# A change to a kernel

A Trainium2 kernel in raw Bass. Each change is traced through the code before it is run; then its result is given, and at the end why.

## The inputs

From the reference program:

~~~python
D_MODEL = 1024
BATCH = 1
SEQ = 512
DEPTH = 1
DEC_BATCH = 1
DEC_SEQ = 32
PAST_LEN = 256
CHUNK = 64
EPS = 1e-6
NEG = -1e30
N_HEADS_A = 16
N_KV_A = 4
GROUP_A = N_HEADS_A // N_KV_A
HEAD_DIM_A = D_MODEL // N_HEADS_A
WINDOW = 128
WIN_CHUNKS = WINDOW // CHUNK
BAND = (WIN_CHUNKS + 1) * CHUNK
N_HEADS_B = 4
DV_B = D_MODEL // N_HEADS_B
DK_B = DV_B // 2
GATE_RANK = 16
GATE_TAU = 16.0
GLA_BLOCK = 16
D_FF = (((8 * D_MODEL + 2) // 3 + 255) // 256) * 256
WA_Q = N_HEADS_A * HEAD_DIM_A
WA_KV = N_KV_A * HEAD_DIM_A
WB_K = N_HEADS_B * DK_B
WB_V = N_HEADS_B * DV_B
SPLIT_SIZES = (WA_Q, WA_KV, WA_KV, WB_K, WB_K, WB_V, WB_V, GATE_RANK, D_MODEL, D_MODEL)
SPLIT_POINTS = tuple(int(v) for v in np.cumsum(SPLIT_SIZES)[:-1])
P_IN = int(sum(SPLIT_SIZES))
kernel_name = "hybrid_swa_sink_gla_stream_step"
_drawn_inputs = setup_inputs
def setup_inputs(seed: int = 0) -> dict:
    key = jax.random.key(seed)
    ks = jax.random.split(key, 20)
    nrm = lambda k, shape, s: jax.random.normal(k, shape, jnp.float32) * s
    L = min(WINDOW, PAST_LEN)
    return {
        "x_prompt": nrm(ks[0], (BATCH, SEQ, D_MODEL), 1.0),
        "x_sample": nrm(ks[1], (DEC_BATCH, DEC_SEQ, D_MODEL), 1.0),
        "cache_swa_k": nrm(ks[2], (DEPTH, DEC_BATCH, L, N_KV_A, HEAD_DIM_A), 1.0),
        "cache_swa_v": nrm(ks[3], (DEPTH, DEC_BATCH, L, N_KV_A, HEAD_DIM_A), 1.0),
        "state_gla": nrm(ks[4], (DEPTH, DEC_BATCH, N_HEADS_B, DK_B, DV_B), 0.5),
        "w_in": nrm(ks[5], (DEPTH, D_MODEL, P_IN), D_MODEL ** -0.5),
        "w_a2": nrm(ks[6], (DEPTH, GATE_RANK, WB_K), GATE_RANK ** -0.5),
        "b_a": nrm(ks[7], (DEPTH, WB_K), 0.1),
        "g_q": 1.0 + nrm(ks[8], (DEPTH, HEAD_DIM_A), 0.02),
        "g_k": 1.0 + nrm(ks[9], (DEPTH, HEAD_DIM_A), 0.02),
        "sinks": nrm(ks[10], (DEPTH, N_HEADS_A), 0.5),
        "g_ob": 1.0 + nrm(ks[11], (DEPTH, DV_B), 0.02),
        "w_out": nrm(ks[12], (DEPTH, D_MODEL, D_MODEL), D_MODEL ** -0.5),
        "g_mix": 1.0 + nrm(ks[13], (DEPTH, D_MODEL), 0.02),
        "g_ffn": 1.0 + nrm(ks[14], (DEPTH, D_MODEL), 0.02),
        "w_gate": nrm(ks[15], (DEPTH, D_MODEL, D_FF), D_MODEL ** -0.5),
        "w_up": nrm(ks[16], (DEPTH, D_MODEL, D_FF), D_MODEL ** -0.5),
        "w_down": nrm(ks[17], (DEPTH, D_FF, D_MODEL), D_FF ** -0.5),
    }
def setup_inputs(seed=0):
    import zlib
    import numpy as np
    out = dict(_drawn_inputs(seed))
    spreads = {}
    factors = {'g_q': 40.533, 'sinks': 200.0, 'g_ob': 8.0, 'g_ffn': 4.048}
    for name, (base, spread) in spreads.items():
        noise = np.random.default_rng([zlib.crc32(name.encode()), seed]).standard_normal(out[name].shape)
        drawn = base * np.exp(spread * noise) if base else spread * noise
        out[name] = __import__('jax').numpy.asarray(drawn.astype(out[name].dtype))
    for name, factor in factors.items():
        out[name] = (out[name] * factor).astype(out[name].dtype)
    return out
~~~

## The kernel

This version passes the check below. Parts that the changes do not touch are left out, as marked.

~~~python
from contextlib import ExitStack
import numpy as np
import concourse.bass as bass
from concourse import mybir
F32 = mybir.dt.float32
F32R = mybir.dt.float32r
I32 = mybir.dt.int32
ALU = mybir.AluOpType
ACT = mybir.ActivationFunctionType
P = 128
D = 1024
SEQ = 512
DEC = 32
T = SEQ + DEC
TH = T // 2
KC = D // P
# ... lines 17 to 20 left out
HEADS_B, DK, DV = 4, 128, 256
# ... lines 22 to 28 left out
RING = 4
AHEAD = RING - 1
LN_EXP, EXP_TANH = "natural_log_exp_and_others", "exp_and_others"
TOK = [(j * P, P) for j in range(SEQ // P)] + [(SEQ, DEC)]
NJ = len(TOK)
SJ = NJ - 1
ROWS_ACT, ROWS_DVE = (0, 2, 4), (1, 3)
SCALE_ACT, SCALE_DVE = (0, 2), (1, 3, 4)
def input_tiles():
# ... lines 38 to 41 left out
    tiles += [("kA", i, [(O_KA + i * P, P)]) for i in range(2)]
    tiles += [("vA", i, [(O_VA + i * P, P)]) for i in range(2)]
    tiles += [("qA", 4 * u + i, [(O_QA + (8 * u + i) * HD, HD), (O_QA + (8 * u + 4 + i) * HD, HD)])
              for u in range(2) for i in range(4)]
    tiles += [("ga", i, [(O_GA + i * P, P)]) for i in range(KC)]
# ... lines 47 to 49 left out
IN_TILES = input_tiles()
N_IN = len(IN_TILES)
TILE_OF = {(kind, i): n for n, (kind, i, _) in enumerate(IN_TILES)}
OUT0 = N_IN
FF_GROUPS = [8, 8, 6]
GU0, DN0 = [], []
_n = OUT0 + KC
# ... lines 57 to 62 left out
USES = [2 if kind in ("vB", "vA", "kA", "qA") else 1 for kind, _, _ in IN_TILES]
# ... lines 64 to 66 left out
    return FF_GROUPS[-1] if n >= DN0[-1] else KC
def uses_before(n):
    return sum(USES[m] for m in range(n % 2, n, 2))
UNITS = [(g, j, par) for g in range(KV_A) for j in range(NJ) for par in range(2)]
NU = len(UNITS)
NB = 4
LAG_T, LAG_V = 3, 4
# ... lines 74 to 79 stand in the diff
def gate_tile(h):
    return 1 + h // 2
GLA_INPUTS = [4 * h + (4 if h else 3) for h in range(HEADS_B)]
GLA_FINISH = [n + (2 if h == HEADS_B - 1 else 1) for h, n in enumerate(GLA_INPUTS)]
def norm_order():
    order = []
    for n in range(N_IN + 1):
        if n >= 1 and IN_TILES[n - 1][0] in ("kA", "qA"):
            order.append(("post", n - 1))
        order += [("gla", h) for h in range(HEADS_B) if n == gla_tile(h, 3)]
    return order
NORMS = norm_order()
def unit_shape(u):
    g, j, par = UNITS[u]
    heads = (4 * g + par, 4 * g + 2 + par)
    lo = P if j == 0 else 0
    hi = P + DEC if j == SJ else 2 * P
    return g, j, par, heads, TOK[j][1], lo, hi
def mixer_program(nc, x_prompt, x_sample, cache_k, cache_v, state, w_in, w_a2, b_a, g_q, g_k, sinks,
                  g_ob, w_out, g_mix, g_ffn, w_gate, w_up, w_down,
                  y_prompt, y_sample, nk_p, nv_p, ns_p, nk_s, nv_s, ns_s):
    with ExitStack() as ctx:
        def sem(name):
            return ctx.enter_context(nc.semaphore(name))
        def tensor(where, name, shape, dt=F32):
            return where.enter_context(nc.sbuf_tensor(name, shape, dt))
        h_hi = tensor(ctx, "h_hi", [P, KC, T], F32R)
        h_lo = tensor(ctx, "h_lo", [P, KC, T], F32R)
        wraw, w_lo = [], []
        for r in range(RING):
            slot = ExitStack()
            wraw.append(tensor(slot, f"wraw{r}", [P, KC, P]))
            slot.close()
# ... lines 113 to 117 left out
        param = tensor(ctx, "param", [P, 24])
        eps = tensor(ctx, "eps", [P, 1])
        one = tensor(ctx, "one", [P, 1])
        sinkb = tensor(ctx, "sinkb", [P, HEADS_A])
        dist = tensor(ctx, "dist", [P, 2 * P])
        sq = tensor(ctx, "sq", [P, 2, T])
        rs = tensor(ctx, "rs", [P, T])
        rt = tensor(ctx, "rt", [P, T])
        rv = tensor(ctx, "rv", [P, T])
# ... lines 127 to 134 stand in the diff
        kout = tensor(mix, "kout", [P, 2, 2 * P])
        gla = ExitStack()
        Sin = tensor(gla, "Sin", [P, HEADS_B, DV])
        wa2 = tensor(gla, "wa2", [RANK, HEADS_B * DK])
        prow = tensor(gla, "prow", [24, P])
        srow = tensor(gla, "srow", [1, HEADS_A])
        kc_tok = tensor(gla, "kc_tok", [P, KV_A * HD])
        cmask = tensor(gla, "cmask", [P, P])
        reset = tensor(gla, "reset", [P, NJ, P + 1])
        lab = tensor(gla, "lab", [P, NJ, P + 1])
        a1T = tensor(gla, "a1T", [RANK, T])
        CB = tensor(gla, "CB", [P, HEADS_B, NJ, P + 1])
        dec = tensor(gla, "dec", [P, 2, NJ])
        att = tensor(gla, "att", [P, NJ, P])
        kot = tensor(gla, "kot", [P, NJ, P])
        S = tensor(gla, "S", [P, 3, DV])
# ... lines 151 to 154 left out
        x32 = tensor(gla, "x32", [P, SEQ])
        x64 = tensor(gla, "x64", [P, SEQ])
        tA = tensor(gla, "tA", [P, NJ * P])
        tB = tensor(gla, "tB", [P, NJ * P])
        tC = tensor(gla, "tC", [P, NJ * P])
        vB = tensor(gla, "vB", [P, 2, NJ, DV])
        Ssmp = tensor(gla, "Ssmp", [P, 2, DV])
        Sfin = tensor(gla, "Sfin", [P, 2, DV])
# ... lines 163 to 169 stand in the diff
        th = tensor(att_mem, "th", [P, 2, T])
        rbu = tensor(att_mem, "rbu", [P, T])
        mx = tensor(att_mem, "mx", [P, NB, 2])
        nm = tensor(att_mem, "nm", [P, NB, 2])
        sd = tensor(att_mem, "sd", [P, NB, 2])
        es = tensor(att_mem, "es", [P, NB, 2])
# ... lines 176 to 181 stand in the diff
        e_lo = tensor(early, "e_lo", [P, EARLY, T], F32R)
        early.close()
        rows = ExitStack()
        ffn_work = ExitStack()
        tensor(rows, "gap_gaT", [P, KC, T])
        x2T = tensor(rows, "x2T", [P, KC, T])
        xtok = tensor(rows, "xtok", [P, NJ, D])
        xTi = tensor(rows, "xTi", [P, 2, T])
        x2g = tensor(rows, "x2g", [P, 2, T])
        rows.close()
# ... lines 192 to 196 left out
        ytok = tensor(ffn_work, "ytok", [P, 2, NJ, P])
        ffn_work.close()
        mix.close()
        f_mem = ExitStack()
        f_hi = tensor(f_mem, "f_hi", [P, KC, T], F32R)
        f_lo = tensor(f_mem, "f_lo", [P, KC, T], F32R)
        f_mem.close()
        G = [ctx.enter_context(nc.psum_tensor(f"G{s}", [P, 2 * 512], F32)) for s in range(2)]
        X = [ctx.enter_context(nc.psum_tensor(f"X{s}", [P, 2 * 512], F32)) for s in range(2)]
        XB = [X[b // 2][:, 512 * (b % 2):512 * (b % 2) + 512] for b in range(4)]
        TURNED = [X[0], X[1], G[1]]
# ... lines 208 to 211 left out
        wload = [sem(f"wload{r}") for r in range(RING)]
        w_split = sem("w_split")
        pool_step = sem("pool_step")
        gemm_done = sem("gemm_done")
        set_free = [sem("set_free0"), sem("set_free1")]
        post_done = sem("post_done")
        in_x = [sem(f"in_x{j}") for j in range(NJ)]
# ... lines 219 to 236 left out
        norm_done = sem("norm_done")
# ... lines 238 to 246 left out
        gla_masked = sem("gla_masked")
        gla_kot = sem("gla_kot")
        gla_upd = sem("gla_upd")
        gla_state = sem("gla_state")
        gla_out = sem("gla_out")
        gla_sq = sem("gla_sq")
# ... lines 253 to 260 stand in the diff
        smax_ok = sem("smax_ok")
        exp_ok = sem("exp_ok")
        prob_ok = sem("prob_ok")
        pt_done = sem("pt_done")
        pt_copied = sem("pt_copied")
        pv_done = sem("pv_done")
        oa_ok = sem("oa_ok")
# ... lines 268 to 290 left out
        def _(sp):
            def load_rows(js):
                for j in js:
                    t0, nt = TOK[j]
                    src = x_sample[0] if j == SJ else x_prompt[0, t0:t0 + nt, :]
                    sp.dma_start(xtok[0:nt, j, :], src).then_inc(in_x[j], 16)
            load_rows(range(NJ))
            def twice(g):
                return g.unsqueeze(1).broadcast_to([1, 2, HD])
            for dst, src in [
# ... lines 301 to 304 left out
                    (prow[G_Q:G_Q + 1, :].rearrange("r (a n) -> r a n", a=2), twice(g_q)),
                    (prow[G_K:G_K + 1, :].rearrange("r (a n) -> r a n", a=2), twice(g_k)),
                    (srow[:, :], sinks)]:
                sp.dma_start(dst, src).then_inc(in_small, 16)
            for n, (_kind, _i, runs) in enumerate(IN_TILES):
                if n == 1:
                    sp.wait_ge(in_small, 16 * N_SMALL)
                    sp.wait_ge(in_x[SJ], 16)
                if n >= RING:
                    sp.wait_ge(gemm_done, n - RING + 1)
                at = 0
                for col, width in runs:
                    src = w_in[0, :, col:col + width].rearrange("(k p) n -> p k n", p=P)
                    sp.dma_start(wraw[n % RING][:, :, at:at + width], src).then_inc(
                        wload[n % RING], 32 // len(runs))
                    at += width
                if n == RING - 1:
                    for dst, src in [(wa2[:, :], w_a2[0]),
                                     (kc_tok[:, :], cache_k[0, 0].rearrange("t h d -> t (h d)")),
                                     (vc[:, :], cache_v[0, 0].rearrange("t h d -> t (h d)")),
                                     (Sin[:, :, :], state[0, 0].rearrange("h k v -> k h v"))]:
                        sp.dma_start(dst, src).then_inc(in_caches, 16)
            def stream(n0, turns, source, kc=KC):
                with sp.Fori(0, turns) as i:
                    for t in range(RING):
                        sp.wait_ge(gemm_done, i * RING + (n0 + t - RING + 1))
                        slot = (n0 + t) % RING
# ... lines 332 to 340 stand in the diff
                stream(GU0[g], 2 * m // RING, lambda i, t: block_of(
                    (w_gate, w_up)[t % 2], 0, KC, i * (2 * P) + (f0 + t // 2) * P))
                stream(DN0[g], KC // RING, lambda i, t: block_of(
                    w_down, f0 * P, m, i * (RING * P) + t * P), kc=m)
                f0 += m
        @block.gpsimd
        def _(pool):
# ... lines 348 to 360 left out
            def low_part(slot, kc=KC):
                pool.tensor_tensor(w_lo[slot][:, 0:kc, :], wraw[slot][:, 0:kc, :],
                                   w_hi[:, slot, 0:kc, :].bitcast(F32), ALU.subtract).then_inc(w_split, 1)
# ... lines 364 to 374 left out
        def _(pe):
            def chunk(slot, ps, kc, last, b_hi, b_lo):
                for b in range(2):
                    cols = slice(b * TH, (b + 1) * TH)
                    o = ps[:, 512 * b:512 * b + TH]
                    pe.matmul(o, w_hi[:, slot, kc, :], b_hi[:, kc, cols], start=(kc == 0), stop=False)
                    pe.matmul(o, w_hi[:, slot, kc, :], b_lo[:, kc, cols], start=False, stop=False)
                    mm = pe.matmul(o, w_lo[slot][:, kc, :], b_hi[:, kc, cols], start=False, stop=(kc == last))
                return mm
# ... lines 384 to 388 left out
            def turn_input(c):
# ... lines 390 to 394 left out
                for j, (t0, nt) in enumerate(TOK):
                    mm = pe.transpose(TURNED[c % 3][:, t0:t0 + nt], xtok[0:nt, j, c * P:(c + 1) * P],
                                      ident[0:nt, 0:nt])
                mm.then_inc(x_turned, 1)
            for c in range(3):
                turn_input(c)
            def gate_logits(h):
# ... lines 402 to 406 left out
                for b in range(2):
                    mm = pe.matmul(X[h % 2][:, 512 * b:512 * b + TH], wa2[:, h * DK:(h + 1) * DK],
                                   a1T[:, b * TH:(b + 1) * TH], start=True, stop=True)
                mm.then_inc(z_done, 1)
            def second_use(n):
                ps = G[n % 2]
                pe.wait_ge(set_free[n % 2], uses_before(n) + 1)
                if IN_TILES[n][0] in ("vB", "vA"):
                    for j, (t0, nt) in enumerate(TOK):
                        mm = pe.transpose(ps[0:nt, j * P:(j + 1) * P], raw[:, n % 2, t0:t0 + nt], ident[:, :])
                else:
                    for b in range(2):
                        mm = pe.matmul(ps[:, 512 * b:512 * b + TH], head_ones[:, :],
                                       sq[:, n % 2, b * TH:(b + 1) * TH], start=True, stop=True)
                mm.then_inc(post_done, 1)
            def gla_scores(h):
# ... lines 423 to 426 left out
                for c in range(NJ - 1):
# ... lines 428 to 434 left out
                    pe.transpose(XB[3][:, k], kT[:, h % 2, k], ident[:, :])
                s = slice(SEQ, T)
                pe.matmul(XB[2][0:DEC, 0:DEC], kL[:, s], qL[:, s], start=True, stop=True)
                pe.transpose(XB[2][0:DEC, P:2 * P], kT[:, h % 2, s], ident[:, :]).then_inc(gla_att, 1)
            def gla_updates(h):
                pe.wait_ge(gla_masked, h + 1)
                pe.wait_ge(gla_kot, h + 1)
                for f in range(2):
                    n = TILE_OF["vB", 2 * h + f]
                    pe.wait_ge(set_free[n % 2], uses_before(n) + 2)
                for c in range(NJ - 1):
                    pe.matmul(XB[c // 2][:, (c % 2) * DV:(c % 2 + 1) * DV], kot[:, c, :],
                              vB[:, h % 2, c, :], start=True, stop=True)
                pe.matmul(XB[3][:, 0:DV], kot[0:DEC, SJ, :], vB[0:DEC, h % 2, SJ, :],
                          start=True, stop=True).then_inc(gla_upd, 1)
            def gla_outputs(h):
                pe.wait_ge(gla_state, h + 1)
                for f in range(2):
                    v = slice(f * P, (f + 1) * P)
                    for c in range(NJ - 1):
                        k = slice(c * P, (c + 1) * P)
                        pe.matmul(XB[2 + f][:, k], vB[:, h % 2, c, v], att[:, c, :], start=True, stop=(c == 0))
                        if c >= 1:
                            pe.matmul(XB[2 + f][:, k], S[:, c - 1, v], qT[:, h % 2, k], start=False, stop=True)
                    pe.matmul(XB[f][:, 0:DEC], vB[0:DEC, h % 2, SJ, v], att[0:DEC, SJ, 0:DEC],
                              start=True, stop=False)
                    mm = pe.matmul(XB[f][:, 0:DEC], Sin[:, h, v], qT[:, h % 2, SEQ:T], start=False, stop=True)
                mm.then_inc(gla_out, 1)
            def gla_squares(h):
                pe.wait_ge(gla_sum, h + 1)
                for b in range(2):
                    mm = pe.matmul(X[0][:, 512 * b:512 * b + TH], ones[:, :],
                                   sq[:, 0, b * TH:(b + 1) * TH], start=True, stop=True)
                mm.then_inc(gla_ssq, 1)
            def keys_out():
                pe.wait_ge(norm_done, NORMS.index(("post", TILE_OF["kA", 1])) + 1)
                pe.wait_ge(gla_norm, HEADS_B)
                for u in range(2):
                    pe.transpose(XB[0][:, u * P:(u + 1) * P], kAT[:, u, SEQ - P:SEQ], ident[:, :])
                    pe.transpose(XB[1][0:DEC, u * P:(u + 1) * P], kAT[:, u, SEQ:T], ident[:, :])
                    mm = pe.transpose(XB[2][:, u * P:(u + 1) * P], kc_tok[:, u * P:(u + 1) * P], ident[:, :])
                mm.then_inc(kt_done, 1)
            def unit_scores(u):
# ... lines 478 to 497 stand in the diff
                pe.wait_ge(prob_ok, u + 1)
                if u >= 1:
                    pe.wait_ge(pt_copied, u)
                for a in range(2):
                    for kt in range(lo // P, 2):
                        nk = min(hi - kt * P, P)
                        c0 = (2 * a + kt) * P
                        mm = pe.transpose(XB[2][0:nk, c0:c0 + nq], prob[0:nq, u % NB, a, kt * P:kt * P + nk],
                                          ident[0:nq, 0:nq])
                mm.then_inc(pt_done, 1)
            def unit_values(u):
                g, j, par, heads, nq, lo, hi = unit_shape(u)
# ... lines 510 to 512 left out
                o = XB[3][par * HD:(par + 1) * HD, 0:2 * P].rearrange("p (a n) -> p a n", a=2)[:, :, 0:nq]
                for kt in range(lo // P, 2):
                    nk = min(hi - kt * P, P)
# ... lines 516 to 519 left out
                    mm = pe.matmul(o, v, probT[0:nk, u % 2, :, kt, 0:nq], start=(kt == lo // P), stop=(kt == 1))
                mm.then_inc(pv_done, 1)
# ... lines 522 to 537 left out
            for u in range(NU + LAG_V):
                n, k = UNIT0 + u // 2, 3 + 4 * (u % 2)
                if u < NU:
# ... lines 541 to 545 left out
            for n in range(N_IN):
# ... lines 547 to 549 left out
                for kc in range(KC):
# ... lines 551 to 554 left out
                    mm = chunk(n % RING, G[n % 2], kc, KC - 1, h_hi, h_lo)
                    if kc == KC - 1:
                        mm.then_inc(gemm_done, 1)
                    for step, args in beside.get((n, kc), ()):
                        step(*args)
            def turn_residual(i):
                if i == 0:
                    for j in range(NJ):
                        pe.wait_ge(in_x[j], 32)
                    pe.wait_ge(oa_ok, NU)
                else:
                    pe.wait_ge(xt_ok, i)
                for j, (t0, nt) in enumerate(TOK):
                    mm = pe.transpose(X[0][:, t0:t0 + nt], xtok[0:nt, j, i * P:(i + 1) * P], ident[0:nt, 0:nt])
                mm.then_inc(xt_done, 1)
            for i in range(KC):
# ... lines 571 to 573 left out
                for kc in range(KC):
# ... lines 575 to 577 left out
                    mm = chunk(n % RING, G[n % 2], kc, KC - 1, m_hi, m_lo)
                    if kc == KC - 1:
                        mm.then_inc(gemm_done, 1)
# ... lines 581 to 584 left out
            def turn_rows(i):
# ... lines 586 to 589 left out
                for j, (t0, nt) in enumerate(TOK):
                    mm = pe.transpose(X[i % 2][0:nt, j * P:(j + 1) * P], x2T[:, i, t0:t0 + nt], ident[:, :])
                mm.then_inc(yt_done, 1)
            for n in range(GU0[0], GU0[0] + RING):
                pe.wait_ge(w_split, n + 1)
                pe.wait_ge(set_free[n % 2], uses_before(n))
                for kc in range(KC):
                    if n == GU0[0]:
                        pe.wait_ge(f_ok, kc + 1)
                    mm = chunk(n % RING, G[n % 2], kc, KC - 1, f_hi, f_lo)
                    if kc == KC - 1:
                        mm.then_inc(gemm_done, 1)
                    if n == GU0[0] and kc == KC - 1:
                        pe.wait_ge(x2_sum, KC)
                        for b in range(2):
                            mm = pe.matmul(X[1][:, 512 * b:512 * b + TH], ones[:, :],
                                           rv[:, b * TH:(b + 1) * TH], start=True, stop=True)
                        mm.then_inc(x2_ssq, 1)
            for g, m in enumerate(FF_GROUPS):
                with pe.Fori(1 if g == 0 else 0, 2 * m // RING) as i:
                    for t in range(RING):
# ... lines 611 to 613 left out
                        for kc in range(KC):
                            mm = chunk(n % RING, G[n % 2], kc, KC - 1, f_hi, f_lo)
                        mm.then_inc(gemm_done, 1)
                before = sum(FF_GROUPS[:g])
                if g < len(FF_GROUPS) - 1:
                    with pe.Fori(0, KC // RING) as i:
                        for t in range(RING):
# ... lines 621 to 623 left out
                            for kc in range(m):
                                if t == 0:
                                    pe.wait_ge(mid_ok, before + kc + 1)
                                mm = chunk(n % RING, G[n % 2], kc, m - 1, h_hi, h_lo)
                            mm.then_inc(gemm_done, 1)
                else:
                    for i in range(KC):
# ... lines 631 to 633 left out
                        for kc in range(m):
                            if i == 0:
                                pe.wait_ge(mid_ok, before + kc + 1)
                            mm = chunk(n % RING, G[n % 2], kc, m - 1, h_hi, h_lo)
                        mm.then_inc(gemm_done, 1)
# ... lines 639 to 642 left out
        def _(act):
            steps = [0]
            def link(ins):
                steps[0] += 1
                ins.then_inc(act_step, 1)
                act.wait_ge(act_step, steps[0])
            def high_part(n, turn=None, kc=KC):
                slot = n % RING
                if turn is None:
                    act.wait_ge(wload[slot], 32 * (n // RING + 1))
                    if n >= RING:
                        act.wait_ge(gemm_done, n - RING + 1)
                else:
                    act.wait_ge(wload[slot], turn * 32 + 32 * (n // RING + 1))
                    act.wait_ge(gemm_done, turn * RING + (n - RING + 1))
                act.activation(w_hi[:, slot, 0:kc, :], wraw[slot][:, 0:kc, :], ACT.Copy).then_inc(hi_done, 1)
# ... lines 659 to 670 left out
            act.activation(rt[:, 0:NJ], rs[:, 0:NJ], ACT.Exp, scale=-0.5).then_inc(r_ok, 1)
# ... lines 672 to 679 left out
            for c in range(KC):
# ... lines 681 to 683 left out
                act.activation(h_hi[:, c, :], TURNED[c % 3][:, 0:T], ACT.Copy,
                               scale=param[:, G_MIX + c:G_MIX + c + 1]).then_inc(h_hi_ok, 1)
            def gate_logs(h):
# ... lines 687 to 689 left out
                act.activation(h2(tB[:, 0:T]), halves(X[h % 2]), ACT.Abs,
                               bias=param[:, B_A + h:B_A + h + 1]).then_inc(z_abs, 1)
# ... lines 692 to 696 left out
            def gla_exps(h, part):
# ... lines 698 to 705 left out
                elif part == 1:
                    act.wait_ge(d_ok, 5 * h + 2)
                    act.activation(tB[:, 0:SEQ], tA[:, 0:SEQ], ACT.Exp, scale=1.0 / TAU).then_inc(e_ok, 1)
                    act.wait_ge(d_ok, 5 * h + 3)
                    act.activation(tC[:, 0:SEQ], tA[:, 0:SEQ], ACT.Exp, scale=1.0 / TAU).then_inc(e_ok, 1)
# ... lines 711 to 716 left out
            def gla_copy_keys(h):
                act.wait_ge(gla_att, h + 1)
                link(act.activation(kot[:, 0:4, :], XB[3].rearrange("p (c n) -> p c n", c=4), ACT.Copy))
                act.activation(kot[0:DEC, SJ, :], XB[2][0:DEC, P:2 * P], ACT.Copy).then_inc(gla_kot, 1)
# ... lines 721 to 729 left out
            def root():
                link(act.activation(rs[:, :], rv[:, :], ACT.Ln))
                act.activation(rt[:, :], rs[:, :], ACT.Exp, scale=-0.5).then_inc(r_ok, 1)
            def free_raw(n):
                last = [m for m in POST_TILES if m < n and m % 2 == n % 2]
                if last and IN_TILES[last[-1]][0] in ("kA", "qA"):
                    act.wait_ge(norm_done, NORMS.index(("post", last[-1])) + 1)
                elif last:
                    act.wait_ge(post_done, POST_TILES.index(last[-1]) + 1)
            def read_out(n):
                kind, i, _ = IN_TILES[n]
                s = n % 2
                ps = halves(G[s])
                act.wait_ge(gemm_done, n + 1)
                if kind == "a1":
                    act.activation(h2(a1T[:, :]), ps[0:RANK], ACT.Copy).then_inc(set_free[s], 1)
                elif kind in ("kB", "qB"):
                    if i >= 2:
                        act.wait_ge(gla_out, i - 1)
                    dst = (kT if kind == "kB" else qT)[:, i % 2, :]
                    act.activation(h2(dst), ps, ACT.Copy,
                                   scale=1.0 if kind == "kB" else float(DK) ** -0.5).then_inc(set_free[s], 1)
                elif kind in ("vB", "vA"):
                    free_raw(n)
                    act.activation(h2(raw[:, s, :]), ps, ACT.Copy).then_inc(set_free[s], 1)
                elif kind in ("kA", "qA"):
# ... lines 756 to 758 left out
                    act.activation(h2(raw[:, s, :]), ps, ACT.Copy).then_inc(set_free[s], 1)
                elif kind == "ga":
# ... lines 761 to 765 left out
                elif kind == "rb":
                    if i >= 1:
                        act.wait_ge(set_free[s], uses_before(n))
                    act.activation(h2(th[:, 0, :]), ps, ACT.Tanh, scale=0.5).then_inc(tanh_ok, 1)
                elif kind == "gb":
                    if i >= 1:
                        act.wait_ge(gb_used, i)
# ... lines 773 to 780 stand in the diff
                act.dma_start(nk_s[0, 0].rearrange("t h d -> t (h d)"), kout[0:DEC, 1, :]).then_inc(out_sem, 16)
                for i in range(2):
                    n = TILE_OF["vA", i]
# ... lines 784 to 789 stand in the diff
                act.dma_start(ns_s[0, 0, h], Ssmp[:, h % 2, :]).then_inc(s_out[h % 2], 16)
            def unit_exp(u):
                g, j, par, heads, nq, lo, hi = unit_shape(u)
                s = u % NB
                act.wait_ge(smax_ok, u + 1)
                for a in range(2):
                    act.activation(prob[0:nq, s, a, lo:hi], prob[0:nq, s, a, lo:hi], ACT.Exp,
                                   bias=nm[0:nq, s, a:a + 1], accum_out=sm[0:nq, s, a:a + 1])
                act.activation(es[0:nq, s, :], sd[0:nq, s, :], ACT.Exp).then_inc(exp_ok, 1)
            def unit_copy(u):
                g, j, par, heads, nq, lo, hi = unit_shape(u)
                act.wait_ge(pt_done, u + 1)
                if u >= 2:
                    act.wait_ge(pv_done, u - 1)
                src = XB[2].rearrange("p (a k n) -> p a k n", a=2, k=2)
                if j < SJ and lo == 0:
                    act.activation(probT[:, u % 2, :, :, :], src, ACT.Copy).then_inc(pt_copied, 1)
                    return
                for kt in range(lo // P, 2):
                    nk = min(hi - kt * P, P)
                    ins = act.activation(probT[0:nk, u % 2, :, kt, 0:nq], src[0:nk, :, kt, 0:nq], ACT.Copy)
                ins.then_inc(pt_copied, 1)
            def slot(u):
                if LAG_T <= u < NU + LAG_T:
                    unit_copy(u - LAG_T)
                if 0 <= u < NU:
                    unit_exp(u)
            def merged_high_part(i):
                act.wait_ge(m_ok, i + 1)
                dst = e_hi if i < EARLY else h_hi
                act.activation(dst[:, i, :], obT[:, i, :], ACT.Copy).then_inc(m_hi_ok, 1)
            for n in range(N_IN):
# ... lines 822 to 824 left out
                if n >= 1 and IN_TILES[n - 1][0] in ("kA", "qA"):
# ... lines 826 to 842 left out
                if n == TILE_OF["ga", 0]:
                    act.preload_act_table_set(EXP_TANH)
                slot(2 * (n - UNIT0))
                if n == N_IN - 1:
# ... lines 847 to 849 left out
                    act.wait_ge(gemm_done, N_IN)
                    for i in range(EARLY, EARLY + 2):
                        merged_high_part(i)
                read_out(n)
                if n == GLA_INPUTS[0]:
                    gla_exps(0, 1)
                if n == GLA_FINISH[-1]:
# ... lines 857 to 862 stand in the diff
                        states_out(h)
                        gla_copy_out(h)
                if n == KEYS_OUT:
                    keys_out()
            for i in range(EARLY + 2, KC):
                merged_high_part(i)
            high_part(N_IN - 1 + AHEAD)
            act.wait_ge(out_sem, 64)
            for i in range(KC):
                n = OUT0 + i
# ... lines 873 to 875 left out
                act.activation(xTi[:, i % 2, :], X[0][:, 0:T], ACT.Copy).then_inc(xt_ok, 1)
# ... lines 877 to 880 left out
                act.activation(f_hi[:, i, :], x2g[:, i % 2, :], ACT.Copy).then_inc(f_hi_ok, 1)
                high_part(n + AHEAD)
            act.preload_act_table_set(LN_EXP)
            act.wait_ge(norm_done, len(NORMS) + 1)
            root()
            act.preload_act_table_set(EXP_TANH)
            def gate_up_turn(n0, i, chunks=lambda n: KC):
                for r in range(2):
# ... lines 889 to 893 left out
                    act.activation(h_hi[:, bass.ds(i * 2 + r, 1), :], fa[:, r:r + 1, :], ACT.Copy)\
# ... lines 895 to 908 left out
            def rows_out(i):
# ... lines 910 to 914 left out
                act.activation(ytok[0:DEC, i % 2, SJ, :], X[i % 2][0:DEC, SEQ:SEQ + P], ACT.Copy).then_inc(y_ok, 1)
# ... lines 916 to 919 left out
                act.dma_start(y_sample[0, :, c], ytok[0:DEC, i % 2, SJ, :]).then_inc(y_out[i % 2], 16)
# ... lines 921 to 929 left out
        def _(dve):
            steps = [0]
            def link(ins):
                steps[0] += 1
                ins.then_inc(dve_step, 1)
                dve.wait_ge(dve_step, steps[0])
            def refine(x, r, t, done=None):
# ... lines 937 to 941 left out
                else:
                    ins.then_inc(done, 1)
            dve.memset(ones[:, :], 1.0).then_inc(const_dve, 1)
            dve.memset(rv[:, 0:NJ], 1.0).then_inc(const_dve, 1)
# ... lines 946 to 963 left out
            dve.tensor_copy(param[:, :], G[0][:, 0:24]).then_inc(param_ok, 1)
            dve.wait_ge(x_root, 1)
            for part in range(2):
                for j in SCALE_DVE:
                    x = xtok[0:TOK[j][1], j, part * D // 2:(part + 1) * D // 2]
                    dve.tensor_scalar(x, x, rt[0:TOK[j][1], j:j + 1], None, ALU.mult).then_inc(x_scaled_dve, 1)
# ... lines 970 to 982 left out
            def gate_sums(h):
# ... lines 984 to 993 left out
                dve.tensor_tensor_scan(CB[:, h, :, :].rearrange("p c n -> p (c n)"),
                                       reset[:, :, :].rearrange("p c n -> p (c n)"),
                                       lab[:, :, :].rearrange("p c n -> p (c n)"), 0.0,
                                       ALU.mult, ALU.add).then_inc(cum_ok, 1)
            def gla_inputs(h, part):
# ... lines 999 to 1005 left out
                def from_boundary(w):
# ... lines 1007 to 1013 left out
                    dve.tensor_tensor(d2, cc[:, :, :, w // 2:w], edge, ALU.subtract).then_inc(d_ok, 1)
                def decayed(w, x, t):
                    x1, x2 = halves_of(w, x[:, :])
                    e1, e2 = halves_of(w, t[:, 0:SEQ])
                    k1, _ = halves_of(w, k[:, 0:SEQ])
                    _, q2 = halves_of(w, q[:, 0:SEQ])
                    dve.tensor_tensor(x1, k1, e1, ALU.mult)
                    link(dve.tensor_tensor(x2, q2, e2, ALU.mult))
                if part == 0:
# ... lines 1023 to 1029 left out
                    dve.tensor_tensor(by(32, tA[:, :].rearrange("p (c n) -> p c n", n=P), NJ), by(32, c, NJ),
                                      mid, ALU.subtract).then_inc(d_ok, 1)
# ... lines 1032 to 1047 left out
                dve.tensor_tensor(x2, halves_of(P, q[:, 0:SEQ])[1], e2, ALU.mult).then_inc(d_ok, 1)
# ... lines 1049 to 1052 left out
                dve.tensor_tensor(q, q, tC[:, 0:T], ALU.mult).then_inc(gla_in, 1)
            def gla_mask(h):
# ... lines 1055 to 1059 left out
                for a in (0, 64):
                    link(dve.tensor_copy(att[a:a + 32, 0:4, a + 32:a + 64], b4(XB[1])[a:a + 32, :, a + 32:a + 64]))
                dve.wait_ge(gla_kot, h + 1)
                dve.tensor_tensor(att[0:DEC, SJ, 0:DEC], XB[2][0:DEC, 0:DEC], cmask[0:DEC, 0:DEC],
                                  ALU.mult).then_inc(gla_masked, 1)
            def gla_states(h):
# ... lines 1066 to 1068 left out
                add = lambda c: XB[c // 2][:, (c % 2) * DV:(c % 2 + 1) * DV]
                link(dve.tensor_copy(S[:, 0, :], add(0)))
                for c in range(1, 4):
                    dst = S[:, c, :] if c < 3 else Sfin[:, h % 2, :]
                    link(dve.scalar_tensor_tensor(out=dst, in0=S[:, c - 1, :], scalar=dec[:, h % 2, c:c + 1],
                                                  in1=add(c), op0=ALU.mult, op1=ALU.add))
                dve.scalar_tensor_tensor(out=Ssmp[:, h % 2, :], in0=Sin[:, h, :], scalar=dec[:, h % 2, SJ:SJ + 1],
                                         in1=XB[3][:, 0:DV], op0=ALU.mult, op1=ALU.add).then_inc(gla_state, 1)
            def mean_square(ps, scale, read):
                dve.tensor_scalar(h2(rv[:, :]), halves(ps), scale, EPS, ALU.mult, ALU.add).then_inc(*read)
# ... lines 1079 to 1081 left out
            def gla_norms(h):
                k = NORMS.index(("gla", h))
# ... lines 1084 to 1087 left out
                refine(rv[:, :], rt[:, :], rs[:, :])
                for f in range(2):
                    o = obT[:, 2 * h + f, :]
                    ins = dve.scalar_tensor_tensor(out=o, in0=o, scalar=param[:, G_OB + f:G_OB + f + 1],
                                                   in1=rt[:, :], op0=ALU.mult, op1=ALU.mult)
                ins.then_inc(norm_done, 1)
            def second_use(n):
                kind, i, _ = IN_TILES[n]
                dve.wait_ge(post_done, POST_TILES.index(n) + 1)
                ps, s = G[n % 2], n % 2
                if kind in ("vB", "vA"):
                    dst = vB[:, (i // 2) % 2] if kind == "vB" else vA
                    f = slice((i % 2) * P, (i % 2) * P + P)
                    link(dve.tensor_copy(dst[:, 0:4, f], ps[:, 0:SEQ].rearrange("p (j n) -> p j n", n=P)))
                    dve.tensor_copy(dst[0:DEC, SJ, f], ps[0:DEC, SEQ:SEQ + P]).then_inc(set_free[s], 1)
                else:
                    mean_square(ps, 1.0 / HD, (set_free[s], 1))
# ... lines 1105 to 1118 stand in the diff
                    ins = dve.tensor_scalar(bias[:, h, :], dist[:, :], -slope, None, ALU.mult)
                link(ins)
                dve.memset(bias[0:CHUNK, hs, 2 * P - CHUNK:2 * P], NEG)
                link(dve.memset(bias[CHUNK:P, hs, 0:CHUNK], NEG))
            def unit_max(u):
                g, j, par, heads, nq, lo, hi = unit_shape(u)
                s = u % NB
                dve.wait_ge(qk_done, u + 1)
                if u >= NB:
                    dve.wait_ge(pt_done, u - NB + 1)
                for a, head in enumerate(heads):
                    ins = dve.tensor_tensor_reduce(
                        prob[0:nq, s, a, lo:hi], XB[u % 2][0:nq, a * 2 * P + lo:a * 2 * P + hi],
                        bias[0:nq, head, lo:hi], 1.0, NEG, ALU.add, ALU.max, mx[0:nq, s, a:a + 1])
                link(ins)
                sink = sinkb[0:nq, heads[0]:heads[1] + 1:2]
                link(dve.tensor_tensor(mx[0:nq, s, :], mx[0:nq, s, :], sink, ALU.max))
                link(dve.tensor_scalar(nm[0:nq, s, :], mx[0:nq, s, :], -1.0, None, ALU.mult))
                dve.tensor_tensor(sd[0:nq, s, :], sink, nm[0:nq, s, :], ALU.add).then_inc(smax_ok, 1)
            def unit_scale(u):
                g, j, par, heads, nq, lo, hi = unit_shape(u)
                s = u % NB
                dve.wait_ge(exp_ok, u + 1)
                link(dve.tensor_tensor(den[0:nq, s, :], sm[0:nq, s, :], es[0:nq, s, :], ALU.add))
                link(dve.reciprocal(rd[0:nq, s, :], den[0:nq, s, :]))
                for a in range(2):
                    o = prob[0:nq, s, a, lo:hi]
                    ins = dve.tensor_scalar(o, o, rd[0:nq, s, a:a + 1], 0.5, ALU.mult, ALU.mult)
                ins.then_inc(prob_ok, 1)
            def unit_out(u):
                g, j, par, heads, nq, lo, hi = unit_shape(u)
                dve.wait_ge(pv_done, u + 1)
                for i in (2 * g, 2 * g + 1):
                    n = TILE_OF["ga", i]
                    dve.wait_ge(set_free[n % 2], uses_before(n) + 1)
                r = slice(par * HD, (par + 1) * HD)
                o = gaT[r, 2 * g:2 * g + 2, TOK[j][0]:TOK[j][0] + nq]
                src = XB[3][r, 0:2 * P].rearrange("p (a n) -> p a n", a=2)[:, :, 0:nq]
                dve.scalar_tensor_tensor(out=o, in0=o, scalar=1.0, in1=src, op0=ALU.add, op1=ALU.mult)\
                    .then_inc(oa_ok, 1)
            def slot(u):
                if 1 <= u <= NU:
# ... lines 1161 to 1165 left out
            def gates(n):
                kind, i, _ = IN_TILES[n]
# ... lines 1168 to 1175 left out
                elif kind == "gb":
                    dve.wait_ge(set_free[s], uses_before(n) + 1)
                    dve.scalar_tensor_tensor(out=obT[:, i, :], in0=th[:, 1, :], scalar=1.0, in1=obT[:, i, :],
                                             op0=ALU.add, op1=ALU.mult).then_inc(gb_used, 1)
                    dve.wait_ge(gb_used, i + 1)
            def merge(i):
                dve.wait_ge(oa_ok, 2 * NJ * (i // 2 + 1))
                dve.tensor_tensor(obT[:, i, :], obT[:, i, :], gaT[:, i, :], ALU.add).then_inc(m_ok, 1)
            def merged_low_part(i):
                dve.wait_ge(m_hi_ok, i + 1)
                hi, lo = (e_hi, e_lo) if i < EARLY else (h_hi, h_lo)
                dve.tensor_tensor(lo[:, i, :], obT[:, i, :], hi[:, i, :].bitcast(F32), ALU.subtract)\
                    .then_inc(m_lo_ok, 1)
            merged = 0
            for n in range(N_IN):
# ... lines 1191 to 1208 left out
                slot(2 * (n - UNIT0))
                if n == N_IN - 1:
                    dve.wait_ge(m_ok, 2 * EARLY)
                    for i in range(EARLY):
                        merged_low_part(i)
                    dve.wait_ge(gemm_done, N_IN)
                    for i in range(EARLY, EARLY + 2):
                        merged_low_part(i)
                gates(n)
                slot(2 * (n - UNIT0) + 1)
# ... lines 1219 to 1224 stand in the diff
                        UNIT0 + (2 * NJ * (merged // 2 + 1) - 1 + LAG_V) // 2 <= n:
                    merge(merged)
                    merged += 1
            for i in range(EARLY + 2, KC):
                merged_low_part(i)
            def add_squares(c):
# ... lines 1231 to 1236 left out
            def f_low_part(c):
                dve.wait_ge(f_hi_ok, c + 1)
                dve.tensor_tensor(f_lo[:, c, :], x2g[:, c % 2, :], f_hi[:, c, :].bitcast(F32), ALU.subtract)\
                    .then_inc(f_ok, 1)
            dve.wait_ge(qk_done, NU)
            dve.wait_ge(out_sem, 64)
            for i in range(KC):
                n = OUT0 + i
                dve.wait_ge(gemm_done, n + 1)
# ... lines 1246 to 1251 left out
                dve.tensor_scalar(x2g[:, i % 2, :], x2T[:, i, :], param[:, G_FFN + i:G_FFN + i + 1], None,
                                  ALU.mult).then_inc(f_in, 1)
# ... lines 1254 to 1258 left out
            k = len(NORMS)
            dve.wait_ge(x2_ssq, 1)
            mean_square(X[1], 1.0 / D, (norm_done, 1))
            dve.wait_ge(norm_done, k + 1)
            dve.wait_ge(r_ok, k + 2)
            refine(rv[:, :], rt[:, :], rs[:, :])
            dve.wait_ge(xt_done, KC)
            before = 0
            for g, m in enumerate(FF_GROUPS):
                with dve.Fori(0, m // 2) as i:
                    for r in range(2):
# ... lines 1270 to 1272 left out
                        dve.wait_ge(gemm_done, i * RING + (n + 1))
# ... lines 1274 to 1285 left out
                        dve.wait_ge(gemm_done, i * RING + (n + 2))
# ... lines 1287 to 1291 left out
                        dve.tensor_tensor(h_lo[:, at, :], fa[:, r:r + 1, :], h_hi[:, at, :].bitcast(F32),
                                          ALU.subtract).then_inc(mid_ok, 1)
                before += m
                with dve.Fori(0, KC // RING) as i:
                    for t in range(RING):
                        n = DN0[g] + t
                        dve.wait_ge(gemm_done, i * RING + (n + 1))
# ... lines 1299 to 1304 left out
def kernel(**inputs):
# ... lines 1306 to 1309 left out
    for name in _INS:
        a = np.ascontiguousarray(inputs[name])
        arrays[f"in_{name}_dram"] = a
        args.append(nc.dram_tensor(f"in_{name}_dram", a.shape, mybir.dt.from_np(a.dtype),
                                   kind="ExternalInput").ap())
# ... lines 1315 to 1319 left out
~~~

## The check

Each version is built for the chip and then run in the instruction-level simulator with its race detector on. The run must end, and the outputs must be finite and agree with the reference within bounds. A version can fail by a data race, a semaphore race, a deadlock, NaN or inf, wrong values, a read of memory that it has not written, or a refusal by the build. The simulator fills memory that was never written with NaN and refuses most reads of bytes that still belong to an earlier tile. The race detector takes semaphore waits and drains, with what follows from them, as order. Queue order serves between TensorE's matmuls and transposes, except in the row-tile case below; on another engine it does not order a compute instruction's write after an earlier compute instruction's read, whatever the distance. It also counts as data races, when nothing orders them, two engines on one PSUM bank and 32-partition quadrant, reads included; two matmuls from different row tiles of one tiling mode into one bank and quadrant; and two Pool instructions in which different Q7 cores both read or both write the same 16 partitions, the cores being counted from each operand's start partition. A wait on an engine's compute instruction covers its earlier compute instructions. Most reads of SBUF or PSUM bytes last written under another tensor's name are refused, padding included.

## Change 1, to the kernel above

~~~diff
--- before.py
+++ after.py
@@ -74,6 +74,7 @@
 UNIT0 = TILE_OF["ga", 1]
 EARLY = 3
 KEYS_OUT = TILE_OF["qA", 2]
+KEYS_LOW = TILE_OF["ga", 0]
 BIAS0 = TILE_OF["qA", 1]
 def gla_tile(h, step):
     return 7 + 4 * h + (0, 1, 1, 2)[step]
@@ -127,8 +128,13 @@
         G_MIX, G_FFN, B_A, G_OB, G_Q, G_K = 0, 8, 16, 20, 22, 23
         mix = ExitStack()
         obT = tensor(mix, "obT", [P, KC, T])
-        kAT = tensor(mix, "kAT", [P, 2, T])
-        kcT = tensor(mix, "kcT", [P, 2, P])
+        kA = ExitStack()
+        kAT = tensor(kA, "kAT", [P, 2, T])
+        kA.close()
+        k_lo = tensor(mix, "k_lo", [P, 2, T], F32R)
+        k_hi = tensor(mix, "k_hi", [P, 2, T], F32R)
+        kc_hi = tensor(mix, "kc_hi", [P, 2, P], F32R)
+        kc_lo = tensor(mix, "kc_lo", [P, 2, P], F32R)
         vA = tensor(mix, "vA", [P, NJ, KV_A * HD])
         vc = tensor(mix, "vc", [P, KV_A * HD])
         raw = tensor(mix, "raw", [P, 2, T])
@@ -163,7 +169,7 @@
         gla.close()
         att_mem = ExitStack()
         gaT = tensor(att_mem, "gaT", [P, KC, T])
-        qAT = tensor(att_mem, "qAT", [P, KC, T])
+        q_hi = tensor(att_mem, "q_hi", [P, KC, T], F32R)
         bias = tensor(att_mem, "bias", [P, HEADS_A, 2 * P])
         prob = tensor(att_mem, "prob", [P, NB, 2, 2 * P])
         probT = tensor(att_mem, "probT", [P, 2, 2, 2, P])
@@ -176,6 +182,7 @@
         sm = tensor(att_mem, "sm", [P, NB, 2])
         den = tensor(att_mem, "den", [P, NB, 2])
         rd = tensor(att_mem, "rd", [P, NB, 2])
+        q_lo = tensor(att_mem, "q_lo", [P, KC, T], F32R)
         att_mem.close()
         early = ExitStack()
         e_hi = tensor(early, "e_hi", [P, EARLY, T], F32R)
@@ -253,8 +260,11 @@
         gla_sum = sem("gla_sum")
         gla_ssq = sem("gla_ssq")
         gla_norm = sem("gla_norm")
+        q_normed = sem("q_normed")
+        qk_hi_ok = sem("qk_hi_ok")
         kt_done = sem("kt_done")
         kt_out = sem("kt_out")
+        k_split = sem("k_split")
         out_sem = sem("out_sem")
         s_out = [sem("s_out0"), sem("s_out1")]
         qk_done = sem("qk_done")
@@ -332,9 +342,13 @@
                         sp.dma_start(wraw[slot][:, 0:kc, :], source(i, t)).then_inc(wload[slot], 32)
             def block_of(w, row0, kc, col):
                 return w[0, row0:row0 + kc * P, bass.ds(col, P)].rearrange("(k p) n -> p k n", p=P)
-            stream(OUT0, 1, lambda i, t: block_of(w_out, 0, KC, t * P))
-            sp.wait_ge(pt_done, NU)
-            load_rows(range(NJ))
+            for t in range(RING):
+                if t == RING - 1:
+                    sp.wait_ge(pt_done, NU)
+                    load_rows(range(NJ))
+                sp.wait_ge(gemm_done, OUT0 + t - RING + 1)
+                slot = (OUT0 + t) % RING
+                sp.dma_start(wraw[slot][:, :, :], block_of(w_out, 0, KC, t * P)).then_inc(wload[slot], 32)
             stream(OUT0 + RING, KC // RING - 1, lambda i, t: block_of(w_out, 0, KC, (i + 1) * (RING * P) + t * P))
             f0 = 0
             for g, m in enumerate(FF_GROUPS):
@@ -478,20 +492,24 @@
                 g, j, par, heads, nq, lo, hi = unit_shape(u)
                 if u == 0:
                     pe.wait_ge(kt_out, 1)
+                    pe.wait_ge(k_split, 1)
                     pe.wait_ge(norm_done, len(NORMS))
                 if u >= 2:
                     pe.wait_ge(smax_ok, u - 1)
                 hf = slice((g % 2) * HD, (g % 2) * HD + HD)
                 t0 = TOK[j][0]
                 for a, head in enumerate(heads):
-                    q = qAT[hf, 4 * (g // 2) + head % 4, t0:t0 + nq]
+                    q = (hf, 4 * (g // 2) + head % 4, slice(t0, t0 + nq))
                     o = XB[u % 2][0:nq, a * 2 * P:(a + 1) * 2 * P]
                     if j == SJ:
-                        pe.matmul(o[:, 0:P], q, kcT[hf, g // 2, :], start=True, stop=True)
-                        mm = pe.matmul(o[:, P:P + DEC], q, kAT[hf, g // 2, SEQ:T], start=True, stop=True)
+                        bands = [(o[:, 0:P], kc_hi, kc_lo, (hf, g // 2, slice(0, P))),
+                                 (o[:, P:P + DEC], k_hi, k_lo, (hf, g // 2, slice(SEQ, T)))]
                     else:
-                        mm = pe.matmul(o[:, lo:hi], q, kAT[hf, g // 2, t0 - P + lo:t0 - P + hi],
-                                       start=True, stop=True)
+                        bands = [(o[:, lo:hi], k_hi, k_lo, (hf, g // 2, slice(t0 - P + lo, t0 - P + hi)))]
+                    for ob, b_hi, b_lo, k in bands:
+                        pe.matmul(ob, q_hi[q], b_hi[k], start=True, stop=False)
+                        pe.matmul(ob, q_hi[q], b_lo[k], start=False, stop=False)
+                        mm = pe.matmul(ob, q_lo[q], b_hi[k], start=False, stop=True)
                 mm.then_inc(qk_done, 1)
             def unit_turn(u):
                 g, j, par, heads, nq, lo, hi = unit_shape(u)
@@ -773,8 +791,8 @@
                     act.activation(h2(th[:, 1, :]), ps, ACT.Tanh, scale=0.5).then_inc(set_free[s], 1)
             def keys_out():
                 act.wait_ge(kt_done, 1)
-                link(act.activation(kout[:, 0, :], XB[0][:, 0:2 * P], ACT.Copy))
-                link(act.activation(kcT[:, :, :], XB[2][:, 0:2 * P].rearrange("p (u n) -> p u n", u=2), ACT.Copy))
+                act.activation(kout[:, 0, :], XB[0][:, 0:2 * P], ACT.Copy)
+                act.activation(kc_hi[:, :, :], XB[2][:, 0:2 * P].rearrange("p (u n) -> p u n", u=2), ACT.Copy)
                 act.activation(kout[0:DEC, 1, :], XB[1][0:DEC, 0:2 * P], ACT.Copy).then_inc(kt_out, 1)
                 act.wait_ge(kt_out, 1)
                 act.dma_start(nk_p[0, 0].rearrange("t h d -> t (h d)"), kout[:, 0, :]).then_inc(out_sem, 16)
@@ -784,6 +802,14 @@
                     act.wait_ge(set_free[n % 2], uses_before(n) + 2)
                 act.dma_start(nv_p[0, 0].rearrange("t h d -> t (h d)"), vA[:, SJ - 1, :]).then_inc(out_sem, 16)
                 act.dma_start(nv_s[0, 0].rearrange("t h d -> t (h d)"), vA[0:DEC, SJ, :]).then_inc(out_sem, 16)
+            def split_high(n):
+                kind, i, _ = IN_TILES[n]
+                if kind == "kA":
+                    act.wait_ge(norm_done, NORMS.index(("post", n)) + 1)
+                    act.activation(k_hi[:, i, :], kAT[:, i, :], ACT.Copy).then_inc(qk_hi_ok, 1)
+                else:
+                    act.wait_ge(q_normed, i + 1)
+                    act.activation(q_hi[:, i, :], raw[:, n % 2, :], ACT.Copy).then_inc(qk_hi_ok, 1)
             def states_out(h):
                 act.wait_ge(gla_state, h + 1)
                 act.dma_start(ns_p[0, 0, h], Sfin[:, h % 2, :]).then_inc(s_out[h % 2], 16)
@@ -857,6 +883,8 @@
                     gla_exps(HEADS_B - 1, 2)
                 if n < N_IN - 1:
                     high_part(n + AHEAD)
+                if n >= 1 and IN_TILES[n - 1][0] in ("kA", "qA"):
+                    split_high(n - 1)
                 slot(2 * (n - UNIT0) + 1)
                 for h in range(HEADS_B):
                     if n == gla_tile(h, 2):
@@ -1105,14 +1133,25 @@
                     dve.wait_ge(set_free[s], uses_before(n) + 2)
                     dve.wait_ge(r_ok, NORMS.index(("post", n)) + 2)
                     refine(rv[:, :], rt[:, :], rs[:, :])
-                    dst, g = (kAT, G_K) if kind == "kA" else (qAT, G_Q)
-                    dve.scalar_tensor_tensor(out=dst[:, i, :], in0=raw[:, s, :], scalar=param[:, g:g + 1],
-                                             in1=rt[:, :], op0=ALU.mult, op1=ALU.mult).then_inc(norm_done, 1)
-            def biases(pair):
-                if pair == 0:
+                    dst, g, done = (kAT[:, i, :], G_K, norm_done) if kind == "kA" else (raw[:, s, :], G_Q, q_normed)
+                    dve.scalar_tensor_tensor(out=dst, in0=raw[:, s, :], scalar=param[:, g:g + 1],
+                                             in1=rt[:, :], op0=ALU.mult, op1=ALU.mult).then_inc(done, 1)
+            def query_low(n):
+                i = IN_TILES[n][1]
+                if i == 0:
                     for r in range(2):
                         dve.wait_ge(s_out[r], 32 * HEADS_B // 2)
                     dve.wait_ge(gla_ssq, HEADS_B)
+                dve.wait_ge(qk_hi_ok, 2 + i + 1)
+                dve.tensor_tensor(q_lo[:, i, :], raw[:, n % 2, :], q_hi[:, i, :].bitcast(F32), ALU.subtract)\
+                    .then_inc(norm_done, 1)
+            def keys_low():
+                dve.wait_ge(kt_out, 1)
+                dve.tensor_tensor(kc_lo[:, :, :], XB[2][:, 0:2 * P].rearrange("p (u n) -> p u n", u=2),
+                                  kc_hi[:, :, :].bitcast(F32), ALU.subtract)
+                dve.tensor_tensor(k_lo[:, :, :], kAT[:, :, :], k_hi[:, :, :].bitcast(F32), ALU.subtract)\
+                    .then_inc(k_split, 1)
+            def biases(pair):
                 hs = slice(2 * pair, 2 * pair + 2)
                 for h in range(2 * pair, 2 * pair + 2):
                     slope = float(np.float32(2.0 ** (-8.0 * (h + 1) / HEADS_A)))
@@ -1219,6 +1258,10 @@
                 for h in range(HEADS_B):
                     if n == gla_tile(h, 3):
                         gla_norms(h)
+                if n >= 1 and IN_TILES[n - 1][0] == "qA":
+                    query_low(n - 1)
+                if n == KEYS_LOW:
+                    keys_low()
                 if BIAS0 <= n < BIAS0 + HEADS_A // 2:
                     biases(n - BIAS0)
                 while merged < KC and TILE_OF["gb", merged] <= n and \
~~~

### Trace

**Step 1. Inventory, in diff order.**
- `KEYS_LOW`: a new tile index.
- `mix`: `kAT` is allocated in `kA` and closed, so `k_lo` takes the same bytes. `k_hi`, `kc_hi`, `kc_lo` are new and `kcT` is gone.
- `att_mem`: `q_hi` stands where `qAT` was, and `q_lo` is appended last.
- Semaphores `q_normed`, `qk_hi_ok`, `k_split` are new.
- SP: four w_out loads are unrolled, with the row reload before the fourth.
- `unit_scores`: three F32R matmuls per band, plus a `k_split` wait.
- ACT: `keys_out` loses two links and writes `kc_hi`; `split_high` is new, and so is its call.
- DVE: the q result goes into `raw`; `query_low` and `keys_low` are new; the `s_out`/`gla_ssq` waits move out of `biases`.

**Step 2. Space.**
Top-level tensors per partition: h 34816, weight slots 16384 (`slot.close()` suggests w_lo shares them), w_hi 16384, three 512-byte constants as inferred from the omitted lines, small ones about 224, dist 1024, sq 4352, rs/rt/rv 6528. That is about 81248.
Mix: obT 17408 + k_lo 4352 + k_hi 4352 + kc 2048 + vA 5120 + vc 1024 + raw 4352 + kout 2048 = 40704.
Att: 17408 + 17408 + 16384 + 8192 + 4096 + 4352 + 2176 + 7·32 = 70240, and with q_lo 87648.
The sum is 209600 against about 208 KiB. It fits by about 3.2 KiB, subject to the omitted allocations.

**Step 3. Tile numbers.**
From the printed constants, the per-head B tiles are 1–16, kA 17, 18, vA 19, 20, qA 21–28, ga from 29. Hence BIAS0 = 22, KEYS_OUT = 23, KEYS_LOW = 29, UNIT0 = 30. `gla_tile(3, 3)` is 21.

**Step 4. Does `norm_done` keep its order?**
NORMS is gla0, gla1, gla2, post17, post18, gla3, post21…post28. For q the increment moves from `second_use` to `query_low(n - 1)` in the same iteration, after `gla_norms`. gla3 is at n=21, before post21 at n=22, so all positions hold. The total is unchanged, so `norm_done, k + 1` at the end still matches.

**Step 5. Can ACT and DVE block each other?**
At n=22 ACT does the root, `read_out(22)`, `high_part`, then `split_high(21)`, which waits `q_normed` ≥ 1. DVE gives that in `second_use(21)`, needing only `r_ok` and `post_done` from earlier work. `query_low(21)` then waits `qk_hi_ok` ≥ 3: two kA splits (n=18, 19) plus this one.
At n=23, `free_raw(23)` waits on post21, which ACT enabled in its own iteration 22. A middle trip, n=25, has the same shape. The last is n=29: `split_high(28)` waits `q_normed` ≥ 8.
`split_high(17)` at n=18 stands after `gla_exps(HEADS_B - 1, 2)`, so DVE's remaining gla inputs are fed first. The ga branch of `read_out` is omitted; no printed line makes it wait on the last norm. No cycle appears.

**Step 6. Is `raw` safe as q storage?**
DVE rewrites `raw[:, s, :]` in place after `post_done` and `r_ok`. ACT reads it after `q_normed`. DVE rereads it after `qk_hi_ok`, which follows ACT's wait on `q_normed`, so the same-engine read after write has a semaphore path, as the Trainium skill's VectorE page demands. The next ACT write of that half is at n+2, behind `free_raw`'s `norm_done`, now given after the low part has read. The call for kA/qA is in omitted lines, though the function's branch plainly serves them.

**Step 7. `k_lo` over `kAT`.**
`keys_low` reads `kAT` and writes the identical bytes element for element in fp32 `tensor_tensor`. That instruction has no 2-port mode, so no half-offset stream arises. Other `kAT` readers are PE transposes (before `kt_done`, hence before `kt_out`) and ACT splits (before `qk_hi_ok` and `kt_out`). DVE's own `kAT` write reaches it through norm_done → ACT → qk_hi_ok. Nothing reads the name `kAT` afterwards. Is `kc_hi` complete at `kt_out`? It precedes the incrementing ACT instruction, which the wait covers; `kout` for the DMAs likewise, so the dropped links are not missed.

**Step 8. XB[2] until n=29.**
DVE reads XB[2] long after the transposes. The next PE writer is `unit_turn(0)`, behind `prob_ok`, itself behind `qk_done`, behind `k_split`. ACT's read ended at `kt_out`. No bank conflict.

**Step 9. Aliased gla memory.**
`q_hi` covers offsets 17408–34816: CB, dec, att, kot, S and a little of an omitted tensor. DVE's readers precede `q_normed`. PE's readers of att and S precede gla3's output, and `q_normed` follows `gla_norms(3)`, which depends on it.
`q_lo` starts at 70240. By the inferred sizes Ssmp and Sfin end near 73312, so q_lo[0] lands on bytes being sent out. `query_low` at i=0 waits `s_out[r]` ≥ 64: two heads times two DMAs of 16. `biases(0)` runs after it in iteration 22, so the moved waits still cover the bias region.

**Step 10. Score matmuls.**
Each band runs start, middle, stop before the next. For j=SJ the second band's start clears the bank's bits only after the first band's sum is finished, and data stays. Row tiles change at u=10, whose bank XB[0] was last used by u=8, and `smax_ok` ≥ 9 separates them. `q_hi`, `k_hi`, `q_lo`, `kc_lo` all reach PE through `norm_done` and `k_split`. Operands are F32R on both sides, written as F32R by ACT or DVE like h_hi/h_lo. The dropped lo·lo term is tiny even with g_q times 40.

**Step 11. SP reordering.**
The fourth load now waits `pt_done` ≥ 40. That comes from units beside the input tiles, which need no OUT0+3 weights. ACT first wants that load in `high_part(OUT0 + 3)`, after the first residual turn. Gemm waits are OUT0−3…OUT0 and slots match the old formula. `xtok` at 34816 starts exactly after q_hi, over bias and prob, both finished by `pt_done`.

**Step 12. Later overlays.**
x2T over q_hi and f_lo over the k tensors are written by DVE after `qk_done` ≥ NU. vA and kout leave under `out_sem` ≥ 64, and vA's PE reads end before `pv_done`. f_lo's tail now meets the head of raw, whose readers ended before `qk_hi_ok`.

**Step 13. Weighing.**
No fault was found. The riskiest access is the write of `q_lo[:, 0, :]` over Ssmp/Sfin, closed by `dve.wait_ge(s_out[r], 32 * HEADS_B // 2)`. Residual risk is the small space margin and omitted waits in ACT. The forecast is a pass.

Verdict before the run: it passes the check (chance of passing: 82 in 100).

### Result

The version passed the check.

## Why change 1 passed

A near version failed with a data race:

~~~text
RaceCondition: Single-core race (core 0)
WRITE(q_lo) without proper synchronization with prior op READ(Sfin) that updates s_out0 to 48, but this WRITE only waited on s_out0 >= 32. The prior op is SDMA packets on HWDGE queue of Activation (qActDynamicHW) engines 0,1,2,3,4,5,6,7,8,9,10,11,12,13,14,15 (#4 on engine 0).
Prior Instruction I-6699 : ACT DMACopy wait:S[gla_state]>=3 out=[dt.float32@out_4_dram_set+65536:[[256, 128], [1, 256]]] in=[dt.float32@Sfin_set:[[512, 128], [1, 256]]] queue=qActDynamicHW mode=Copy oob_is_err=True cce_op=AluOpType.bypass single_packet=False ant_dge_precooked=True  update:S[s_out0]+=16
[cut]
~~~

From that version to this one:

~~~diff
--- before.py
+++ after.py
@@ -1139,4 +1139,8 @@
             def query_low(n):
                 i = IN_TILES[n][1]
+                if i == 0:
+                    for r in range(2):
+                        dve.wait_ge(s_out[r], 32 * HEADS_B // 2)
+                    dve.wait_ge(gla_ssq, HEADS_B)
                 dve.wait_ge(qk_hi_ok, 2 + i + 1)
                 dve.tensor_tensor(q_lo[:, i, :], raw[:, n % 2, :], q_hi[:, i, :].bitcast(F32), ALU.subtract)\
@@ -1149,8 +1153,4 @@
                     .then_inc(k_split, 1)
             def biases(pair):
-                if pair == 0:
-                    for r in range(2):
-                        dve.wait_ge(s_out[r], 32 * HEADS_B // 2)
-                    dve.wait_ge(gla_ssq, HEADS_B)
                 hs = slice(2 * pair, 2 * pair + 2)
                 for h in range(2 * pair, 2 * pair + 2):
~~~

The easiest place to break is the new `q_lo`, appended at the end of `att_mem`. Its first slice covers bytes that `Ssmp` and `Sfin` held in `gla`. `states_out` sends those out by DMA on the ACT queue, and each head's two DMAs add 16 apiece to `s_out[h % 2]`.

In this version `query_low` runs `dve.wait_ge(s_out[r], 32 * HEADS_B // 2)` for both `r` at `i == 0`, before the write. The value is 64: two heads times two DMAs times 16 per semaphore. Nothing can add more, so 64 means all four have landed.

In the near version the same wait stood in `biases` under `pair == 0`. At n = 22 the loop calls `query_low(n - 1)` before `biases(n - BIAS0)`, so the write came first. The message shows it: the write of `q_lo` had only `s_out0 >= 32`, while I-6699 reads `Sfin` and brings the count to 48. Its `gla_state>=3` and the offset 65536 = 2·128·256 make it head 2's state. Where the 32 was waited is not printed, likely in the left-out lines of `gla_states`.

The deciding rule, that an engine's write over a DMA's source must be ordered after that DMA's completion, here by a wait for the full count, comes from the message and from the Trainium skill's DMA page. `biases(0)` still follows the moved waits.

On a chip. No chip run of this version is shown, and a pass in the simulator leaves that open.

The trace in hindsight. The forecast was right. Step 9 decided it: it placed `q_lo` from 70240 over `Ssmp` and `Sfin`, found the 64 in `query_low`, and noted that `biases(0)` comes later in iteration 22. One sentence of step 12 is false: the readers of the head of `raw` did not all end before `qk_hi_ok`. `query_low` reads `raw[:, n % 2, :]` only after `dve.wait_ge(qk_hi_ok, 2 + i + 1)`, as step 6 itself says. The overlay is safe by another path: that read increments `norm_done`, PE waits for `len(NORMS)` of it before its first scores, and DVE waits `qk_done` >= `NU` before it writes `f_lo`. Recounted: 81248 + 40704 + 87648 = 209600, which leaves about 3,200 bytes; `NU` is 40; u=8 is covered by `smax_ok` at 9. Steps 2 and 9 rested on inferred sizes in left-out declarations, step 5 on the unprinted `ga` branch, and step 6 on an unprinted call. The pass settles the doubts about space and deadlock, and the near version's message confirms that `q_lo` overlaps `Sfin`.

To carry over. When a tensor is appended over memory that outgoing DMAs still read, find the first instruction that writes those bytes in loop order and check that the full-count wait stands before it, not only before another tensor's write in the same iteration.
